# A change to a kernel

A Trainium2 kernel in Tile for eight cores. Each change is traced through the code before it is run; then its result is given, and at the end why.

## The reference

~~~python
import jax, jax.numpy as jnp
from jax import lax
import numpy as np
D_MODEL = 1024
BATCH = 1
SEQ = 1024
DEPTH = 1
D_PLE = 256
RWKV_WIDTH = D_MODEL // 2
HEAD_SIZE = 64
N_HEADS = RWKV_WIDTH // HEAD_SIZE
POOL_WIDTH = D_MODEL - RWKV_WIDTH
POOL_WINDOWS = (2, 4, 8, 16)
N_POOL_GROUPS = len(POOL_WINDOWS)
POOL_GROUP = POOL_WIDTH // N_POOL_GROUPS
DECAY_LORA = 64
AAA_LORA = 64
GATE_LORA = 128
RWKV_SPLITS = (RWKV_WIDTH, 2 * RWKV_WIDTH, 3 * RWKV_WIDTH, 3 * RWKV_WIDTH + DECAY_LORA, 3 * RWKV_WIDTH + DECAY_LORA + AAA_LORA)
RWKV_IN = 3 * RWKV_WIDTH + DECAY_LORA + AAA_LORA + GATE_LORA
IN_WIDTH = RWKV_IN + POOL_WIDTH
D_FF = -(-8 * D_MODEL // (3 * 256)) * 256
ALPHA = (2.0 * DEPTH) ** 0.25
BETA = (8.0 * DEPTH) ** -0.25
LN_EPS = 1e-5
GN_EPS = 1e-5 * HEAD_SIZE
kernel_name = 'hybrid_rwkv7_pool_deepnorm'
def layer_norm(x, g, b, eps=LN_EPS):
    xf = x.astype(jnp.float32)
    mu = jnp.mean(xf, axis=-1, keepdims=True)
    var = jnp.mean(jnp.square(xf - mu), axis=-1, keepdims=True)
    return ((xf - mu) * lax.rsqrt(var + eps) * g + b).astype(x.dtype)
def token_shift(z):
    return jnp.pad(z, ((0, 0), (1, 0), (0, 0)))[:, :-1]
def wkv7(r, w, k, v, a, b):
    B_, T_, H_, N_ = r.shape
    def step(S, inp):
        r_t, w_t, k_t, v_t, a_t, b_t = inp
        Sa = jnp.einsum('bhvk,bhk->bhv', S, a_t)
        S = S * w_t[:, :, None, :] + Sa[..., None] * b_t[:, :, None, :] + v_t[..., None] * k_t[:, :, None, :]
        y = jnp.einsum('bhvk,bhk->bhv', S, r_t)
        return S, y
    xs = tuple(jnp.moveaxis(t, 1, 0) for t in (r, w, k, v, a, b))
    S0 = jnp.zeros((B_, H_, N_, N_), jnp.float32)
    _, ys = lax.scan(step, S0, xs)
    return jnp.moveaxis(ys, 0, 1)
def rwkv7_time_mix(z, mu, w0, wl_up, a0, al_up, gl_up, k_k, k_a, r_k, lnx_g, lnx_b):
    B_, T_, _ = z.shape
    f32 = jnp.float32
    zs = z + (token_shift(z) - z) * mu
    r, k, v, wd, ad, gd = jnp.split(zs, RWKV_SPLITS, axis=-1)
    w_log = -jax.nn.softplus(-(w0 + jnp.tanh(wd) @ wl_up)) - 0.5
    decay = jnp.exp(-jnp.exp(w_log.astype(f32)))
    a = jax.nn.sigmoid(a0 + ad @ al_up)
    g = jax.nn.sigmoid(gd) @ gl_up
    def heads(t):
        return t.astype(f32).reshape(B_, T_, N_HEADS, HEAD_SIZE)
    kk = heads(k * k_k)
    kk = kk / jnp.maximum(jnp.sqrt(jnp.sum(kk * kk, axis=-1, keepdims=True)), 1e-12)
    k2 = k * (1.0 + (a - 1.0) * k_a)
    rh, kh, vh, ah = heads(r), heads(k2), heads(v), heads(a)
    y = wkv7(rh, heads(decay), kh, vh, -kk, kk * ah)
    m = jnp.mean(y, axis=-1, keepdims=True)
    var = jnp.mean(jnp.square(y - m), axis=-1, keepdims=True)
    y = (y - m) * lax.rsqrt(var + GN_EPS) * lnx_g.reshape(N_HEADS, HEAD_SIZE) + lnx_b.reshape(N_HEADS, HEAD_SIZE)
    y = y + jnp.sum(rh * kh * r_k, axis=-1, keepdims=True) * vh
    y = y.reshape(B_, T_, RWKV_WIDTH) * g.astype(f32)
    return y.astype(z.dtype)
def multiscale_pool(u, pool_w, pool_scale):
    B_, T_, _ = u.shape
    f32 = jnp.float32
    uf = u.astype(f32).reshape(B_, T_, N_POOL_GROUPS, POOL_GROUP)
    c = jnp.cumsum(uf, axis=1)
    pos = jnp.arange(1, T_ + 1, dtype=f32)
    outs = []
    for j, W in enumerate(POOL_WINDOWS):
        cj = c[:, :, j]
        c_prev = jnp.pad(cj, ((0, 0), (W, 0), (0, 0)))[:, :T_]
        cnt = jnp.minimum(pos, float(W))
        outs.append((cj - c_prev) / cnt[None, :, None] - uf[:, :, j])
    d = jnp.stack(outs, axis=2)
    y = jnp.einsum('btgc,gcd->btgd', d, pool_w.astype(f32)).reshape(B_, T_, POOL_WIDTH)
    return (y * pool_scale.astype(f32)).astype(u.dtype)
def setup_float32(seed: int = 0) -> dict:
    key = jax.random.key(0)
    ks = jax.random.split(key, 32)
    f32 = jnp.float32
    L, D = DEPTH, D_MODEL
    def nrm(k, shape, scale):
        return jax.random.normal(k, shape, f32) * scale
    lin = jnp.linspace(0.0, 1.0, RWKV_WIDTH, dtype=f32)
    return {
        'x': nrm(ks[0], (BATCH, SEQ, D), 1.0),
        'p': nrm(ks[1], (L, BATCH, SEQ, D_PLE), 1.0),
        'ln_in_g': 1.0 + nrm(ks[2], (D,), 0.02),
        'ln_in_b': nrm(ks[3], (D,), 0.02),
        'w_in': nrm(ks[4], (L, D, IN_WIDTH), D ** -0.5),
        'mu_shift': jax.random.uniform(ks[5], (L, RWKV_IN), f32),
        'w0': (-6.0 + 5.0 * lin ** 0.85)[None, :] + nrm(ks[6], (L, RWKV_WIDTH), 0.1),
        'wl_up': nrm(ks[7], (L, DECAY_LORA, RWKV_WIDTH), 0.1 * DECAY_LORA ** -0.5),
        'a0': nrm(ks[8], (L, RWKV_WIDTH), 0.1),
        'al_up': nrm(ks[9], (L, AAA_LORA, RWKV_WIDTH), 0.1 * AAA_LORA ** -0.5),
        'gl_up': nrm(ks[10], (L, GATE_LORA, RWKV_WIDTH), GATE_LORA ** -0.5),
        'k_k': 0.85 + nrm(ks[11], (L, RWKV_WIDTH), 0.05),
        'k_a': 1.0 + nrm(ks[12], (L, RWKV_WIDTH), 0.05),
        'r_k': nrm(ks[13], (L, N_HEADS, HEAD_SIZE), 0.1),
        'lnx_g': 1.0 + nrm(ks[14], (L, RWKV_WIDTH), 0.02),
        'lnx_b': nrm(ks[15], (L, RWKV_WIDTH), 0.02),
        'pool_w': nrm(ks[16], (L, N_POOL_GROUPS, POOL_GROUP, POOL_GROUP), POOL_GROUP ** -0.5),
        'pool_scale': 1.0 + nrm(ks[17], (L, POOL_WIDTH), 0.1),
        'w_out': nrm(ks[18], (L, D, D), BETA * D ** -0.5),
        'ln1_g': 1.0 + nrm(ks[19], (L, D), 0.02),
        'ln1_b': nrm(ks[20], (L, D), 0.02),
        'ffn_gate': nrm(ks[21], (L, D, D_FF), D ** -0.5),
        'ffn_up': nrm(ks[22], (L, D, D_FF), D ** -0.5),
        'ffn_down': nrm(ks[23], (L, D_FF, D), BETA * D_FF ** -0.5),
        'pl_proj': nrm(ks[24], (L, D_PLE, D), BETA * D_PLE ** -0.5),
        'pl_gate': nrm(ks[25], (L, D, D), D ** -0.5),
        'ln2_g': 1.0 + nrm(ks[26], (L, D), 0.02),
        'ln2_b': nrm(ks[27], (L, D), 0.02),
    }
def reference_float32(x, p, ln_in_g, ln_in_b, w_in, mu_shift, w0, wl_up, a0, al_up, gl_up, k_k, k_a, r_k,
              lnx_g, lnx_b, pool_w, pool_scale, w_out, ln1_g, ln1_b, ffn_gate, ffn_up, ffn_down,
              pl_proj, pl_gate, ln2_g, ln2_b):
    h = layer_norm(x, ln_in_g, ln_in_b)
    for i in range(DEPTH):
        z = h @ w_in[i]
        z_rwkv, u = z[..., :RWKV_IN], z[..., RWKV_IN:]
        y_a = rwkv7_time_mix(z_rwkv, mu_shift[i], w0[i], wl_up[i], a0[i], al_up[i], gl_up[i],
                             k_k[i], k_a[i], r_k[i], lnx_g[i], lnx_b[i])
        y_b = multiscale_pool(u, pool_w[i], pool_scale[i])
        mix = jnp.concatenate([y_a, y_b], axis=-1) @ w_out[i]
        h = layer_norm(ALPHA * h + mix, ln1_g[i], ln1_b[i])
        f = (jax.nn.silu(h @ ffn_gate[i]) * (h @ ffn_up[i])) @ ffn_down[i]
        e = jax.nn.sigmoid(h @ pl_gate[i]) * (p[i] @ pl_proj[i])
        h = layer_norm(ALPHA * h + f + e, ln2_g[i], ln2_b[i])
    return h
_drawn_inputs = setup_float32
def setup_float32(seed=0):
    import zlib
    import numpy as np
    out = dict(_drawn_inputs(seed))
    spreads = {}
    factors = {'ln_in_b': 2.889,
     'wl_up': 8.0,
     'a0': 7.12,
     'al_up': 7.602,
     'k_k': 8.0,
     'k_a': 6.015,
     'lnx_g': 22.424,
     'lnx_b': 22.735,
     'ln1_g': 2.8,
     'ln1_b': 2.901,
     'ln2_g': 7.852,
     'ln2_b': 8.736,
     'pool_scale': 2.856}
    for name, (base, spread) in spreads.items():
        noise = np.random.default_rng([zlib.crc32(name.encode()), seed]).standard_normal(out[name].shape)
        drawn = base * np.exp(spread * noise) if base else spread * noise
        out[name] = __import__('jax').numpy.asarray(drawn.astype(out[name].dtype))
    for name, factor in factors.items():
        out[name] = (out[name] * factor).astype(out[name].dtype)
    return out
def setup_inputs():
    return {k: jnp.asarray(v).astype(jnp.bfloat16) for k, v in setup_float32(0).items()}
def reference(**inputs):
    out = reference_float32(**{k: v.astype(jnp.float32) for k, v in inputs.items()})
    return jax.tree.map(lambda v: v.astype(jnp.bfloat16), out)
~~~

## The kernel

This version passes the check below. Parts that the changes do not touch are left out, as marked.

~~~python
import ml_dtypes
import numpy as np
import concourse.bass as bass
from concourse import mybir
from concourse.kernels.custom_comms.mesh import tile_mesh_alltoall_device
from concourse.libnrt import PhysicalAddress, get_dma_mask_from_physical, logical_to_physical_core_id
from contextlib import ExitStack
AF = mybir.ActivationFunctionType
OP = mybir.AluOpType
BF = mybir.dt.bfloat16
F32 = mybir.dt.float32
ALL = ("core_a", "core_b", "hbm")
GROUPS = [list(range(8))]
CDEC = float(np.exp(-0.5))
ALPHA = float(2.0 ** 0.25)
LN_EPS = 1e-5
GN_EPS = 1e-5 * 64
NFF = 22
LEVELS = (2, 4, 8, 16, 32)
WIDE = ("ident", "rst", "up_s", "up_i", "cen", "ones")
HALF = ("id64", "us64", "u1", "l2", "l4", "l8", "l16", "l32")
KO = (0, 4, 1, 5, 2, 6, 3, 7)
# ... lines 23 to 43 left out
    def upper(b):
        return ((s // (2 * b)) == (t // (2 * b))) & ((t // b) % 2 == 1) & ((s // b) % 2 == 0)
# ... lines 46 to 71 left out
def kernel(tc, ins, outs):
    nc = tc.nc
    out = outs[0]
    V, A, G, PE, SP = nc.vector, nc.scalar, nc.gpsimd, nc.tensor, nc.sync
# ... lines 76 to 79 left out
    NT = tab.shape[1]
# ... lines 81 to 84 left out
    def cm(h, j):
        return (j // 2) * 4 + h * 2 + (j % 2)
    with ExitStack() as top:
# ... lines 88 to 92 left out
        masks = cp.tile([128, NT], BF, name="masks")
        wz = cp.tile([128, 512], BF, name="wz")
        V.memset(wz[:], 0.5)
        def warm(n, t):
            for _ in range(n):
                PE.matmul(t, lhsT=wz[:, 0:128], rhs=wz[:, 0:t.shape[-1]], start=True, stop=True)
        def mk(n):
            if n in WIDE:
                o = WIDE.index(n) * 128
                return masks[:, o:o + 128]
            o = len(WIDE) * 128 + HALF.index(n) * 64
            return masks[:, o:o + 64]
        ident = mk("ident")
        A.preload_act_table_set("natural_log_exp_and_others")
        xo = f1.tile([128, 1024], BF, name="xo")
        SP.dma_start(out=xo[:, 0:512], in_=ins["x"][0, :, 0:512])
        A.dma_start(out=xo[:, 512:1024], in_=ins["x"][0, :, 512:1024])
        vrA = f1.tile([18, 128], BF, name="vrA")
        A.dma_start(out=vrA[0:8, :], in_=ins["ln_in_g"].rearrange("(k p) -> k p", p=128))
        SP.dma_start(out=vrA[8:16, :], in_=ins["ln_in_b"].rearrange("(k p) -> k p", p=128))
        G.dma_start(out=masks[:, 0:256], in_=tab_d[:, 0:256])
        G.dma_start(out=masks[:, 256:NT], in_=tab_d[:, 256:NT])
        A.dma_start(out=vrA[16:18, :], in_=ins["mu_shift"][0, 1536:1792].rearrange("(j c) -> j c", j=2))
        wsl = f1.tile([128, 8, 448], BF, name="wsl")
# ... lines 117 to 121 left out
        mub = f1.tile([128, 1, 64], BF, name="mub")
        for i_, o_ in ((0, 512),):
            SP.dma_start(out=mub[:, i_, :], in_=ins["mu_shift"][0:1, bass.ds(pid * 64 + o_, 64)].to_broadcast([128, 64]))
        wsh = f1.tile([128, 1, 8, 64], BF, name="wsh")
        vrB = f1.tile([10, 128], BF, name="vrB")
        vrC = fa.tile([20, 128], BF, name="vrC")
        def dup(r, n):
            return vrB[r:r + n, :].rearrange("j (h c) -> j h c", h=2)
        wal = cp.tile([128, 64], BF, name="wal")
        G.dma_start(out=wal[0:64, :], in_=ins["wl_up"][0])
        G.dma_start(out=wal[64:128, :], in_=ins["al_up"][0])
        for r, nm in ((2, "w0"), (3, "a0"), (4, "k_k")):
            G.dma_start(out=dup(r, 1), in_=ins[nm][0:1, :].unsqueeze(1).to_broadcast([1, 2, 64]))
        G.dma_start(out=dup(5, 1), in_=ins["k_a"][0:1, :].unsqueeze(1).to_broadcast([1, 2, 64]))
        G.dma_start(out=dup(6, 1), in_=ins["r_k"][0, 0:1, :].unsqueeze(1).to_broadcast([1, 2, 64]))
# ... lines 137 to 142 left out
        glt = cp.tile([128, 64], BF, name="glt")
        lgx = cp.tile([128, 64], BF, name="lgx")
        lbx = cp.tile([128, 64], BF, name="lbx")
        bandt = cp.tile([128, 4, 128], BF, name="bandt")
        edget = cp.tile([128, 2, 4, 16], BF, name="edget")
        vecA = cp.tile([128, 18], F32, name="vecA")
        derl = cp.tile([128, 2], F32, name="derl")
        vec = cp.tile([128, 30], F32, name="vec")
        der = cp.tile([128, 16], F32, name="der")
        ybT = cp.tile([128, 4, 128], BF, name="ybT")
        ycat = cp.tile([128, 8, 64], BF, name="ycat")
        ysend = cp.tile([128, 8, 64], BF, name="ysend")
        pin = cp.tile([128, 256], BF, name="pin")
        plp = cp.tile([128, 2, 1024], BF, name="plp")
        hTo = cp.tile([128, 8, 130], BF, name="hTo")
        G.memset(hTo[:, :, 0:2], 0.0)
        hTa = cp.tile([128, 8, 128], BF, name="hTa")
        zs = cp.tile([128, 3, 2, 256], BF, name="zs")
        lgg = cp.tile([128, 8, 64], BF, name="lgg")
        bvg = cp.tile([128, 8, 64], BF, name="bvg")
        epsg = cp.tile([128, 1], F32, name="epsg")
        V.memset(epsg[:], GN_EPS)
        epsl = cp.tile([128, 1], F32, name="epsl")
        V.memset(epsl[:], LN_EPS)
        ln15 = cp.tile([128, 1], F32, name="ln15")
        V.memset(ln15[:], 15.0 * float(np.log(2.0)))
        rst = fa.tile([128, 4, 128], BF, name="rst")
        G.tensor_copy(out=rst[:], in_=mk("rst").unsqueeze(1).to_broadcast([128, 4, 128]))
        def ln_stats(halves, pool, tagp):
            st = pool.tile([128, 2, 6], F32, name=tagp + "st")
            mv = pool.tile([128, 2], F32, name=tagp + "mv")
            rs = pool.tile([128, 1], F32, name=tagp + "rs")
            nb = pool.tile([128, 1], F32, name=tagp + "nb")
            for q in range(2):
                V.bn_stats(out=st[:, q, :], in_=halves[q])
            V.bn_aggr(out=mv[:], in_=st[:])
            A.activation(rs[:], mv[:, 1:2], AF.Ln, bias=epsl[:])
            A.activation(rs[:], rs[:], AF.Exp, scale=-0.5)
            V.scalar_tensor_tensor(out=nb[:], in0=mv[:, 0:1], scalar=-1.0, in1=rs[:], op0=OP.mult, op1=OP.mult)
            return rs, nb
# ... lines 183 to 197 left out
        hTe = [f1.tile([128, 8, 4, 130], BF, name="hTe%d" % i) for i in range(2)]
        lsend = f1.tile([128, 2, 130], BF, name="lsend")
        lg = fa.tile([128, 8, 2, 130], BF, name="lg")
        pm = top.enter_context(tc.psum_pool(name="pm", bufs=1))
        def bank(shape, dt=F32, nm="b"):
            return pm.tile(shape, dt, name=nm, tag="ps", bufs=6)
        def bank2(shape, dt=F32, nm="c"):
            return pm.tile(shape, dt, name=nm, tag="psq", bufs=2)
        UN = {"k": (256, 8), "r": (320, 7), "v": (384, 9)}
        zp = {n: bank([128, 2, 256], F32, "z" + n) for n in UN}
        ACTE, PEE, DVEE = mybir.EngineType.Activation, mybir.EngineType.PE, mybir.EngineType.DVE
        zwarm = zp["v"][:].rearrange("p a b -> p (a b)")
        with tc.manual_schedule(engines={ACTE, PEE, DVEE}):
# ... lines 211 to 215 left out
            xh = f1.tile([128, 1024], BF, name="xh")
# ... lines 217 to 225 left out
            t1l = f1.tile([128, 2, 128], F32, name="t1l")
# ... lines 227 to 237 left out
            def vrows(r_, n_, o_):
                vps = bank2([128, 32], BF, "vps2")
                PE.transpose(vps[:, 0:n_], r_[:], ident[0:n_, 0:n_])
                V.tensor_copy(out=vec[:, o_:o_ + n_], in_=vps[:, 0:n_])
# ... lines 242 to 248 left out
        PLE = mybir.EngineType.Pool
        order = ExitStack()
        order.enter_context(tc.manual_schedule(engines={PLE}))
        wu = wp.tile([128, 8, 512], BF, name="wu", offset=16384 + 67584)
# ... lines 253 to 263 left out
        wout = wp.tile([128, 8, 1024], BF, name="wout", offset=0)
        gate = [wp.tile([128, 8, 1408], BF, name="gate%d" % i, offset=16384 + i * 22528) for i in range(2)]
        up = [wp.tile([128, 8, 1408], BF, name="up0", offset=16384 + 45056)]
        seed = hTe[1][0:1, 0, 0, 2:3]
        hTl = cp.tile([128, 8, 32], BF, name="hTl")
        G.tensor_copy(out=wout[0:1, 0, 0:1], in_=seed)
        G.tensor_copy(out=gate[0][0:1, 0, :].rearrange("p (q c) -> p q c", q=2)[:, :, 0], in_=hTe[1][0:1, 0, 0, 2:4])
        G.tensor_copy(out=up[0][0:1, 0, :].rearrange("p (q c) -> p q c", q=2)[:, :, 0], in_=hTe[1][0:1, 0, 0, 2:4])
        poolw = cp.tile([128, 4, 128], BF, name="poolw")
        G.tensor_copy(out=poolw[0:1, 0, 0:1], in_=seed)
        G.tensor_copy(out=glt[0:1, 0:1], in_=seed)
        G.tensor_copy(out=lgx[0:1, 0:1], in_=seed)
        G.tensor_copy(out=lbx[0:1, 0:1], in_=seed)
        G.tensor_copy(out=bandt[0:1, 0, 0:1], in_=seed)
        G.tensor_copy(out=edget[0:1, 0, 0, 0:1], in_=seed)
        G.tensor_copy(out=pin[0:1, 0:1], in_=seed)
        G.tensor_copy(out=plp[0:1, 0, 0:1], in_=seed)
        G.tensor_copy(out=gate[1][0:1, 0, 0:1], in_=seed)
        SP.dma_start(out=wu[:], in_=winv[:, :, 1792:2304])
        def halo(piece):
            V.tensor_copy(out=hTe[piece][:, 1:8, :, 1], in_=hTe[piece][:, 0:7, :, 129])
        def zmm(n, piece, which=(0, 1), ks=range(4)):
            col = UN[n][0]
            taps = 2 if n == "k" else 1
            for tap in which[:taps]:
                for k in ks:
                    kk_ = piece * 4 + k
                    lt = wsl[:, kk_, col:col + 64] if tap == 0 else wsh[:, 0, kk_, :]
                    for q in range(2):
                        for h in range(2):
                            c0 = q * 4 + h * 2
                            PE.matmul(zp[n][64 * h:64 * h + 64, q, :], lhsT=lt, rhs=hTe[piece][:, c0:c0 + 2, k, 2 - tap:130 - tap], start=(piece == 0 and tap == 0 and k == 0 and q == 0), stop=(piece == 1 and tap == taps - 1 and k == 3 and q == 1))
        E32 = ("thw", "cs", "nrm", "csm")
        def ta(shape, dt, nm):
            if nm in ("sq", "rn", "rk"):
                return fa.tile(shape, dt, name=nm, tag="e16", bufs=2)
            if nm in E32:
                return fa.tile(shape, dt, name=nm, tag="e32", bufs=4)
            return fa.tile(shape, dt, name=nm)
# ... lines 303 to 330 left out
        def c4(t):
            return t[:].rearrange("p (a b) -> p a b", a=4)
        t1s = {}
        t2s = {}
        def shift_a(n):
            vi = UN[n][1]
            ps = zp[n]
            t1s[n] = t1 = fa.tile([128, 2, 256], F32, name="t1", tag="t1", bufs=1)
            t2s[n] = t_ = fa.tile([128, 2, 256], BF, name="t2", tag="t2", bufs=1)
            G.memset(t_[0:64, 0, 0:1], 0.0)
            A.activation(t1[:], ps[:], AF.Identity, scale=der[:, vi:vi + 1])
        def shift_b(n):
            vi = UN[n][1]
            ps, t_ = zp[n], t2s[n]
            A.activation(t_[:, :, 1:256], ps[:, :, 0:255], AF.Identity, scale=vec[:, vi:vi + 1])
            A.activation(t_[64:128, :, 0], ps[0:64, :, 255], AF.Identity, scale=vec[0:64, vi:vi + 1])
            A.activation(t_[0:64, 1, 0:1], ps[64:128, 0, 255:256], AF.Identity, scale=vec[64:128, vi:vi + 1])
        def shift_g(n):
            u = list(UN).index(n)
            G.tensor_tensor(out=zs[:, u], in0=t1s[n][:], in1=t2s[n][:], op=OP.add)
        R2 = (slice(0, 64), slice(64, 128))
        def half(n, k):
            return mk(n).unsqueeze(1).to_broadcast([128, k, 64])
        LTd = ta([128, 8, 64], BF, "LTd")
        LTo = ta([64, 8, 64], BF, "LTo")
        U = fa.tile([128, 8, 64], BF, name="U", tag="U", bufs=2)
        M = fa.tile([128, 8, 64], BF, name="M", tag="M", bufs=2)
        bks = {}
        def bscores(jp):
            bks[jp] = bk = [bank([128, 2, 128]) for _ in range(2)]
            for m in range(2):
                for h in range(2):
                    j = jp * 2 + m
                    hs = R2[h]
                    PE.matmul(bk[h][0:64, m, 0:128], lhsT=bn[hs, j, 0:64], rhs=aq[hs, j, 0, :], start=True, stop=True)
                    PE.matmul(bk[h][64:128, m, 0:64], lhsT=bn[hs, j, 64:128], rhs=aq[hs, j, 0, 64:128], start=True, stop=True)
        def bevac(jp):
            gs = slice(jp * 4, jp * 4 + 4)
            for h in range(2):
                c0 = cm(h, jp * 2)
                V.tensor_tensor(out=LTd[:, c0:c0 + 2, :], in0=bks[jp][h][:, :, 0:64], in1=half("us64", 2), op=OP.mult)
            V.tensor_tensor(out=LTd[:, gs, :], in0=LTd[:, gs, :], in1=half("id64", 4), op=OP.add)
            V.tensor_tensor(out=U[:, gs, :], in0=LTd[:, gs, :], in1=half("u1", 4), op=OP.mult)
            ps = bank2([128, 4, 64])
            for i in range(4):
                for r in R2:
                    PE.matmul(ps[r, i, :], lhsT=U[r, jp * 4 + i, :], rhs=mk("id64")[r, :], start=True, stop=True)
            A.copy(M[:, gs, :], ps[:])
        uT = cp.tile([128, 2, 512], BF, name="uT")
        ups = {}
        def umm(ks):
            if 0 in ks:
                ups[0] = bank2([128, 512], F32, "ups")
            for k in ks:
                PE.matmul(ups[0][:], lhsT=hTo[:, k, 2:130], rhs=wu[:, k, :], start=(k == 0), stop=(k == 7))
        def uhalo():
            ups[1] = bank([128, 512], F32, "uph")
            for a in range(2):
                for j in range(4):
                    PE.matmul(ups[1][32 * j:32 * j + 32, :], lhsT=hTl[:, 2 * j + a, :], rhs=wu[:, 2 * j + a, :], start=(a == 0), stop=(a == 1), tile_position=(0, 32 * j))
        with tc.manual_schedule(engines={ACTE, PEE, DVEE}):
# ... lines 392 to 420 left out
                V.tensor_copy(out=e64[:].rearrange("p (q h m) -> p q h m", q=2, h=2)[:, :, h, :], in_=csm[64 * h:64 * h + 64, :, 127:128].rearrange("p (q m) o -> p q (m o)", q=2))
            V.tensor_tensor(out=e64[:], in0=e64[:], in1=mid64[:, 1:9], op=OP.add)
            kz = zp["k"][:].rearrange("p a b -> p (a b)")
            A.activation(kk[:], kz, AF.Identity, scale=vec[:, 4:5])
            V.tensor_tensor(out=sq[:], in0=kk[:], in1=kk[:], op=OP.mult)
            V.tensor_tensor(out=k2[:], in0=k2[:], in1=kz, op=OP.mult)
            psn = bank2([128, 512], F32, "psn")
            PE.matmul(psn[:], lhsT=mk("ones"), rhs=sq[:], start=True, stop=True)
            zmm("v", 0, ks=(2, 3))
            zmm("v", 1)
            for i in range(2):
                G.tensor_copy(out=hTl[:, i * 4:i * 4 + 4, :], in_=hTe[i][:, bass.ds(prev, 1), :, 98:130].rearrange("p r k t -> p (r k) t"))
            G.tensor_scalar(out=sgd[:], in0=sgd[:], scalar1=0.5, scalar2=0.5, op0=OP.mult, op1=OP.add)
            A.activation(eqx[:, :, 0], cs[:, :, 63], AF.Exp, scale=CDEC)
            A.activation(ek[:], csm[:], AF.Exp, scale=CDEC)
            A.activation(eqx[:, :, 1:129], csm[:], AF.Exp, scale=-CDEC)
            shift_a("r")
            QS = (slice(0, 256), slice(256, 512))
            for qs in QS:
                V.tensor_scalar(out=nrm[:, qs], in0=psn[:, qs], scalar1=1e-24, scalar2=None, op0=OP.max)
            for qs in QS:
                A.activation(nrm[:, qs], nrm[:, qs], AF.Ln, scale=float(2.0 ** 30))
                A.activation(rn[:, qs], nrm[:, qs], AF.Exp, bias=ln15[:], scale=-0.5)
            V.tensor_tensor(out=c4(ane), in0=c4(ane), in1=ek[:], op=OP.mult)
            for q in range(2):
                qs = QS[q]
                js = slice(q * 2, q * 2 + 2)
                V.tensor_tensor(out=kkn[:, qs], in0=kk[:, qs], in1=rn[:, qs], op=OP.mult)
                V.tensor_tensor(out=aq[:, js, 0, :], in0=c4(kkn)[:, js], in1=eqx[:, js, 0:128], op=OP.mult)
                V.tensor_tensor(out=bn[:, js], in0=c4(kkn)[:, js], in1=c4(ane)[:, js], op=OP.mult)
            A.activation(f64[:], e64[:], AF.Exp, scale=-CDEC)
            bscores(0)
            umm(range(2))
            bscores(1)
            for h in range(2):
                A.copy(ff[64 * h:64 * h + 64, :].rearrange("p (q m) -> p q m", q=2), f64[:].rearrange("p (q h m) -> p q h m", q=2, h=2)[:, :, h, :])
            umm(range(2, 4))
            shift_b("r")
            bevac(0)
            umm(range(4, 6))
            bevac(1)
            for jp in range(2):
                for h in range(2):
                    c0 = cm(h, jp * 2)
                    A.copy(LTo[:, c0:c0 + 2, :], bks[jp][h][0:64, :, 64:128])
        shift_g("r")
        G.tensor_tensor(out=aq[:, :, 1, :], in0=rz.rearrange("p (a b) -> p a b", a=4), in1=eqx[:, :, 1:129], op=OP.mult)
        G.tensor_tensor(out=kt[:], in0=c4(k2), in1=ek[:], op=OP.mult)
        bc = {}
        def bc_load(nm, pool, **kw):
            t = pool.tile([128, 1024], BF, name="bc_" + nm, **kw)
            if nm.startswith("ln1"):
                G.tensor_copy(out=t[0:1, 0:1], in_=ycat[0:1, 0, 0:1])
            SP.dma_start(out=t[:], in_=ins[nm][0].unsqueeze(0).to_broadcast([128, 1024]))
            bc[nm] = t
        gv = ins["ffn_gate"][0].rearrange("(k p) c -> p k c", p=128)
        uv = ins["ffn_up"][0].rearrange("(k p) c -> p k c", p=128)
        def w_load(wt, src, q):
            SP.dma_start(out=wt[q // 2][:, :, (q % 2) * 704:(q % 2) * 704 + 704], in_=src[:, :, q * 704:q * 704 + 704])
        def w_part(wt, src, lo, hi, k0=0, k1=8):
            SP.dma_start(out=wt[1][:, k0:k1, lo:hi], in_=src[:, k0:k1, 1408 + lo:1408 + hi])
        SP.dma_start(out=poolw[:], in_=ins["pool_w"][0].rearrange("g c d -> c g d"))
        SP.dma_start(out=wout[:], in_=ins["w_out"][0].rearrange("(k p) c -> p k c", p=128))
        SP.dma_start(out=glt[:], in_=ins["gl_up"][0])
        SP.dma_start(out=lgx[:], in_=ins["lnx_g"][0:1, :].to_broadcast([128, 64]))
        SP.dma_start(out=lbx[:], in_=ins["lnx_b"][0:1, :].to_broadcast([128, 64]))
        SP.dma_start(out=bandt[:].rearrange("p g t -> p (g t)"), in_=band_d[:, :])
        SP.dma_start(out=edget[:].rearrange("p a g t -> p (a g t)"), in_=edge_d[bass.ds(pid * 128, 128), :])
        w_load(gate, gv, 0)
        w_load(up, uv, 0)
        w_load(gate, gv, 1)
        w_load(up, uv, 1)
        SP.dma_start(out=pin[:], in_=ins["p"][0, 0])
        SP.dma_start(out=plp[:], in_=ins["pl_proj"][0].rearrange("(k p) c -> p k c", p=128))
        w_part(gate, gv, 0, 256, 0, 2)
        f1s.close()
        f2 = fbs.enter_context(tc.sbuf_pool(name="frontb", bufs=1, reuse_waits="tile"))
        def t2(shape, dt, nm):
            return f2.tile(shape, dt, name=nm)
        QbT = t2([128, 8, 128], BF, "QbT")
        AkT = t2([128, 8, 128], BF, "AkT")
        QkT = t2([128, 8, 128], BF, "QkT")
        U6 = t2([128, 8, 128], BF, "U6")
        vtok = t2([128, 8, 64], BF, "vtok")
        vcen = t2([128, 8, 64], BF, "vcen")
        ktok = t2([128, 8, 64], BF, "ktok")
        btok = t2([128, 8, 64], BF, "btok")
        ga = t2([128, 8, 2, 64], BF, "ga")
        gtok = t2([128, 8, 64], BF, "gtok")
        bon = t2([128, 8], F32, "bon")
        PT = t2([128, 8, 64], BF, "PT")
        QhT = t2([128, 8, 128], BF, "QhT")
        ones = t2([128, 1], BF, "ones")
        kh = ta([128, 4, 128], BF, "kh")
        bh = ta([128, 4, 128], BF, "bh")
        up_s = mk("up_s").unsqueeze(1)
        up_i = mk("up_i").unsqueeze(1)
        G.memset(U6[64:128, :, 0:64], 0.0)
        G.memset(ones[:], 1.0)
        dF = fa.tile([64, 8, 64], F32, name="dF", tag="e32", bufs=4)
        G.tensor_tensor(out=dF[:], in0=ident[0:64, 0:64].unsqueeze(1).to_broadcast([64, 8, 64]), in1=f64[:].unsqueeze(2).to_broadcast([64, 8, 64]), op=OP.mult)
        def level(M, U, b, f1_, f2_, f3_, fpe):
            last = b == 32
            X = fa.tile([128, 8, 64], BF, name="X", tag="X", bufs=2)
            M2 = fa.tile([128, 8, 64], BF, name="M2", tag="M", bufs=2)
            U2 = U6 if last else fa.tile([128, 8, 64], BF, name="U2", tag="U", bufs=2)
            for g in range(2):
                gs = slice(g * 4, g * 4 + 4)
                ps = bank([128, 4, 64])
                for i in range(4):
                    for r in R2:
                        PE.matmul(ps[r, i, :], lhsT=LTd[r, g * 4 + i, :], rhs=M[r, g * 4 + i, :], start=True, stop=True)
                V.tensor_tensor(out=X[:, gs, :], in0=ps[:], in1=half("l%d" % b, 4), op=OP.mult)
            fpe()
            f1_()
            for g in range(2):
                gs = slice(g * 4, g * 4 + 4)
                ps = bank([128, 4, 64])
                for i in range(4):
                    for r in R2[:1] if last else R2:
                        PE.matmul(ps[r, i, :], lhsT=U[r, g * 4 + i, :], rhs=X[r, g * 4 + i, :], start=True, stop=True)
                if last:
                    A.copy(M2[0:64, gs, :], ps[0:64])
                else:
                    A.copy(M2[:, gs, :], ps[:])
                ps = bank([128, 4, 64])
                for i in range(4):
                    for r in R2:
                        PE.matmul(ps[r, i, :], lhsT=X[r, g * 4 + i, :], rhs=U[r, g * 4 + i, :], start=True, stop=True)
                cpy = (lambda o, i: V.tensor_copy(out=o, in_=i)) if g == 0 else A.copy
                if last:
                    for r in R2:
                        cpy(U2[r, gs, r], ps[r])
                else:
                    cpy(U2[:, gs, :], ps[:])
                if g == 0:
                    f2_()
            f3_()
            return M2, U2
        def none():
            pass
        kb = {}
        def kscores(jp, h):
            kb[jp, h] = bk = bank2([128, 2, 256])
            for m in range(2):
                j = jp * 2 + m
                PE.matmul(bk[:, m, :], lhsT=kt[R2[h], j, :], rhs=aq[R2[h], j, :, :].rearrange("p a b -> p (a b)"), start=True, stop=True)
        def amask(jp, h):
            c0 = cm(h, jp * 2)
            V.tensor_tensor(out=AkT[:, c0:c0 + 2, :], in0=kb[jp, h][:, :, 0:128], in1=up_s.to_broadcast([128, 2, 128]), op=OP.mult)
        def qmask(jp, h):
            c0 = cm(h, jp * 2)
            A.copy(QkT[:, c0:c0 + 2, :], kb[jp, h][:, :, 128:256])
            G.tensor_tensor(out=QkT[:, c0:c0 + 2, :], in0=QkT[:, c0:c0 + 2, :], in1=up_i.to_broadcast([128, 2, 128]), op=OP.mult)
        qb = {}
        def qscores(jp, h):
            qb[jp, h] = bk = bank2([128, 2, 128])
            for m in range(2):
                j = jp * 2 + m
                PE.matmul(bk[:, m, :], lhsT=bn[R2[h], j, :], rhs=aq[R2[h], j, 1, :], start=True, stop=True)
        def bmask(jp, h):
            c0 = cm(h, jp * 2)
            V.tensor_tensor(out=QbT[:, c0:c0 + 2, :], in0=qb[jp, h][:], in1=up_i.to_broadcast([128, 2, 128]), op=OP.mult)
# ... lines 584 to 590 left out
            def evac(q, cpy=A.copy):
                cpy(dst[:, q * 4:q * 4 + 4, :].rearrange("p (h m) c -> p m h c", h=2), ps[:, 2 * q:2 * q + 2, :].rearrange("p m (h c) -> p m h c", h=2))
# ... lines 593 to 597 left out
        def gatep():
            psg = bank([128, 8, 64])
            for c in range(8):
                PE.matmul(psg[:, c, :], lhsT=sgd[:, c, :], rhs=glt[:], start=True, stop=True)
            A.copy(gtok[:], psg[:])
        def bonus():
            for h in range(2):
                psb = bank([128, 8])
                for j in range(4):
                    c = cm(h, j)
                    PE.matmul(psb[:, c:c + 1], lhsT=rk[R2[h], j * 128:(j + 1) * 128], rhs=ones[R2[h], :], start=True, stop=True)
                A.copy(bon[:].rearrange("p (q h m) -> p q h m", q=2, h=2)[:, :, h], psb[:].rearrange("p (q h m) -> p q h m", q=2, h=2)[:, :, h])
# ... lines 610 to 612 left out
        if True:
            def vshift():
                shift_b("v")
                shift_g("v")
            M, U = level(M, U, 2, none, none, lambda: (umm(range(6, 8)), shift_a("v"), A.copy(uT[:, 0, :], ups[0][:]), V.scalar_tensor_tensor(out=rk[:], in0=rz, scalar=vec[:, 6:7], in1=k2[:], op0=OP.mult, op1=OP.mult)), lambda: (vrows(vrC, 20, 10), totok(aq[:, :, 0, :], ga[:, :, 1, :])))
# ... lines 618 to 620 left out
            M, U = level(M, U, 4, lambda: V.tensor_copy(out=uT[:, 1, :], in_=ups[1][:]), lambda: amask(0, 0), lambda: (qmask(0, 0), vshift()), lambda: (uhalo(), kscores(0, 0)))
# ... lines 622 to 625 left out
            M, U = level(M, U, 8, lambda: bmask(0, 0), lambda: amask(0, 1), lambda: (qmask(0, 1), gatep()), lambda: (kscores(0, 1), qscores(0, 0)))
            M, U = level(M, U, 16, lambda: bmask(0, 1), lambda: amask(1, 0), lambda: (qmask(1, 0), totok(vz4, vcen[:], True)), lambda: (kscores(1, 0), qscores(0, 1)))
            M, U = level(M, U, 32, lambda: bmask(1, 0), none, none, lambda: (kscores(1, 1), qscores(1, 0)))
            G.tensor_tensor(out=lgg[:], in0=gtok[:], in1=lgx[:].unsqueeze(1).to_broadcast([128, 8, 64]), op=OP.mult)
            dT = t2([128, 4, 128], BF, "dT")
            def pool_band():
                psd = bank([128, 4, 128], F32, "psd")
                for g in range(4):
                    PE.matmul(psd[:, g, :], lhsT=uT[:, 0, g * 128:g * 128 + 128], rhs=bandt[:, g, :], start=(g == 0), stop=False)
                for g in range(4):
                    PE.matmul(psd[:, g, 0:16], lhsT=uT[:, 1, g * 128:g * 128 + 128], rhs=edget[:, 1, g, :], start=False, stop=(g == 3))
                return psd
            cols = ((0, 512), (512, 768), (768, 1024))
            def hmix(n):
                lo, hi = cols[n]
                mix.append((bank if n < 2 else bank2)([128, hi - lo], F32, "mixp"))
                for k in range(lo // 128, hi // 128):
                    PE.matmul(mix[n][:, k * 128 - lo:k * 128 - lo + 128], lhsT=hTa[:, k, :], rhs=ident, start=(k * 128 == lo), stop=False)
            mix = []
            X = fa.tile([128, 8, 64], BF, name="X6", tag="X", bufs=2)
# ... lines 646 to 691 left out
            def pmap(g):
                gs = slice(max(g * 4, 1), g * 4 + 4)
                psp = bank([64, 4, 64])
                for c in range(gs.start, gs.stop):
                    PE.matmul(psp[:, c - g * 4, :], lhsT=ua[:, c, 1, :], rhs=btok[:, c, :], start=True, stop=True)
                V.tensor_tensor(out=PT[0:64, gs], in0=psp[:, gs.start - g * 4:4], in1=dF[:, gs], op=OP.add)
            def qhat(cs_):
                ps = bank([64, 4, 128], F32, "qh")
                for i, c in enumerate(cs_):
                    h, j = (c % 4) // 2, (c // 4) * 2 + c % 2
                    PE.matmul(ps[:, i, :], lhsT=ua[:, c, 1, :], rhs=QbT[:, c, :], start=True, stop=False)
                    PE.matmul(ps[:, i, :], lhsT=ident[:, R2[h]], rhs=aq[:, j, 1, :], start=False, stop=True)
                A.copy(QhT[0:64, cs_.start:cs_.stop, :], ps[:, 0:len(cs_), :])
            ssq = t2([128, 8], F32, "ssq")
            ysq = fa.tile([128, 8, 64], F32, name="ysq", tag="e32", bufs=4)
            yc = fa.tile([128, 8, 64], BF, name="yc", tag="e16", bufs=2)
            psos = {}
            def gn_square(lo, hi):
                if hi - lo == 1:
                    A.activation(ysq[:, lo], psos[lo][:, 0], AF.Square, accum_out=ssq[:, lo:hi])
                else:
                    A.activation(ysq[:, lo:hi], psos[lo][:], AF.Square)
            def gn_sum(lo, hi):
                V.tensor_reduce(out=ssq[:, lo:hi], in_=ysq[:, lo:hi], axis=mybir.AxisListType.X, op=OP.add)
            def gn_rs(lo, hi):
                A.activation(ssq[:, lo:hi], ssq[:, lo:hi], AF.Ln, bias=epsg[:], scale=1.0 / 64)
                A.activation(ssq[:, lo:hi], ssq[:, lo:hi], AF.Exp, scale=-0.5)
            def gn_gain(lo, hi):
                V.tensor_tensor(out=yc[:, lo:hi], in0=psos[lo][:], in1=lgg[:, lo:hi], op=OP.mult)
            def gn_out(e, lo, hi, between=None):
                e.tensor_tensor(out=yc[:, lo:hi], in0=yc[:, lo:hi], in1=ssq[:, lo:hi].unsqueeze(2).to_broadcast([128, hi - lo, 64]), op=OP.mult)
                if between:
                    between()
                e.tensor_tensor(out=ysend[:, lo:hi], in0=yc[:, lo:hi], in1=bvg[:, lo:hi], op=OP.add)
            Ss = {}
            psq = {}
            def base(c):
                if c < 7:
                    psq[c] = bank2([128, 64], F32, "psq")
                    PE.matmul(psq[c][:], lhsT=ktok[:, c:c + 2, :].rearrange("p a b -> p (a b)"), rhs=vcen[:, c, :], start=True, stop=False)
                    PE.matmul(psq[c][:], lhsT=btok[:, c:c + 2, :].rearrange("p a b -> p (a b)"), rhs=ua[:, c, 0, :], start=False, stop=(c == 0))
            def state(c):
                Ss[c] = Sn = f2.tile([128, 64], BF, name="S", tag="S", bufs=7)
                if c:
                    PE.matmul(psq[c][:], lhsT=PT[:, c:c + 2, :].rearrange("p a b -> p (a b)"), rhs=Ss[c - 1][:], start=False, stop=True)
                V.tensor_copy(out=Sn[:], in_=psq[c][:])
                if c:
                    base(c + 1)
            def opart(lo, hi):
                pso = (bank2 if lo == 7 else bank)([128, hi - lo, 64], F32, "pso")
                psos[lo] = pso
                for c in range(lo, hi):
                    PE.matmul(pso[:, c - lo, :], lhsT=QkT[:, c, :], rhs=vcen[:, c, :], start=(c == lo), stop=False)
                    PE.matmul(pso[:, c - lo, :], lhsT=QbT[:, c, :], rhs=ua[:, c, 0, :], start=False, stop=False)
            def spart(c, lo, hi):
                PE.matmul(psos[lo][:, c - lo, :], lhsT=QhT[:, c, :], rhs=Ss[c - 1][:], start=False, stop=(c == hi - 1))
            def ymix(k):
                for n, (lo, hi) in enumerate(cols):
                    PE.matmul(mix[n][:], lhsT=ybT[:, k, :], rhs=wout[:, 4 + k, lo:hi], start=False, stop=False)
# ... lines 751 to 754 left out
            state(0)
            pmap(0)
            base(1)
            hmix(0)
            A.copy(dT[:], psd[:])
            state(1)
            pmap(1)
            state(2)
            qhat(range(1, 4))
            hmix(1)
            state(3)
            psy = bank([128, 4, 128], F32, "psy")
            for g in range(4):
                PE.matmul(psy[:, g, :], lhsT=poolw[:, g, :], rhs=dT[:, g, :], start=True, stop=True)
            def yb(gs):
                for g in gs:
                    A.activation(ybT[:, g, :], psy[:, g, :], AF.Identity, scale=vec[:, 10 + g:11 + g])
            opart(0, 4)
            for c in range(1, 4):
                spart(c, 0, 4)
            yb(range(2))
            gn_square(0, 4)
            state(4)
            qhat(range(4, 6))
            state(5)
            gn_sum(0, 4)
            yb(range(2, 3))
            qhat(range(6, 8))
            gn_rs(0, 4)
            state(6)
            gn_gain(0, 4)
            opart(4, 6)
            spart(4, 4, 6)
            spart(5, 4, 6)
            opart(6, 7)
            spart(6, 6, 7)
            gn_square(4, 6)
            gn_sum(4, 6)
            gn_square(6, 7)
            gn_out(G, 0, 4)
            opart(7, 8)
            spart(7, 7, 8)
            hmix(2)
            ymix(0)
            ymix(1)
            pps = bank2([128, 2, 128], BF, "ppT")
            for k in range(2):
                PE.transpose(pps[:, k, :], pin[:, k * 128:(k + 1) * 128], ident)
            pT = cp.tile([128, 2, 128], BF, name="pT")
            ymix(2)
            gn_gain(4, 6)
            gn_gain(6, 7)
            gn_square(7, 8)
            gn_gain(7, 8)
            gn_rs(4, 8)
            yb(range(3, 4))
            ymix(3)
            up.append(wp.tile([128, 8, 1408], BF, name="up1", offset=16384 + 67584))
            gn_out(V, 4, 8, lambda: G.tensor_copy(out=up[1][0:1, 0, 0:1], in_=yc[0:1, 4, 0:1]))
            A.copy(pT[:], pps[:])
            pqs = []
            def pproj(n):
                pqs.append(bank2([128, 512], F32, "ppp"))
                warm(2 * n, pqs[n][:])
                for k in range(2):
                    PE.matmul(pqs[n][:], lhsT=pT[:, k, :], rhs=plp[:, k, n * 512:n * 512 + 512], start=(k == 0), stop=(k == 1))
            pp = cp.tile([128, 1024], BF, name="pp")
            pproj(0)
            A.copy(pp[:, 0:512], pqs[0][:])
            yinc = ycc.remote_dma_broadcast_einops(ycat[:], ysend[:], remote_sem=ycc.sems[0], rearrange="R P S F -> S P R F")
            fbs.close()
            fas.close()
            for o_ in (512, 960):
                G.tensor_copy(out=up[1][0:1, 0, o_:o_ + 1], in_=ysend[0:1, 0, 0:1])
            G.tensor_copy(out=gate[1][0:1, 2, 0:1], in_=ysend[0:1, 0, 0:1])
            for o_ in (256, 1024):
                G.tensor_copy(out=gate[1][0:1, 0, o_:o_ + 1], in_=ysend[0:1, 0, 0:1])
            ycc.wait_inc(ycc.sems[0], yinc, acquire=[ycat[:]])
            yex.close()
        with tc.sbuf_pool(name="back", bufs=1, reuse_waits="tile") as bp:
            w_part(up, uv, 0, 512)
            w_part(gate, gv, 0, 256, 2, 8)
            for glo, ghi, lo, hi in ((256, 1024, 512, 960), (1024, 1408, 960, 1408)):
                w_part(gate, gv, glo, ghi)
                w_part(up, uv, lo, hi)
            down = bp.tile([128, NFF, 1024], BF, name="down")
            if True:
                yps = [bank([128, 2, 128], BF, "yps") for _ in range(2)]
                yaT = bp.tile([128, 4, 128], BF, name="yaT")
                for k in range(4):
                    PE.transpose(yps[k // 2][:, k % 2, :], ycat[:, 2 * k:2 * k + 2, :].rearrange("p a b -> p (a b)"), ident)
                V.tensor_copy(out=yaT[:, 0:2], in_=yps[0][:])
                A.copy(yaT[:, 2:4], yps[1][:])
                for n, (lo, hi) in enumerate(cols):
                    for k in range(4):
                        PE.matmul(mix[n][:], lhsT=yaT[:, k, :], rhs=wout[:, k, lo:hi], start=False, stop=(k == 3))
                bc_load("ln1_g", bp)
                bc_load("ln1_b", bp)
                plg = wp.tile([128, 8, 1024], BF, name="plg", offset=0)
                SP.dma_start(out=plg[:], in_=ins["pl_gate"][0].rearrange("(k p) c -> p k c", p=128))
                x1 = bp.tile([128, 1024], BF, name="x1", tag="x1", bufs=1)
                st1 = bp.tile([128, 3, 6], F32, name="st1")
                mv1 = bp.tile([128, 2], F32, name="mv1")
                rs1 = bp.tile([128, 1], F32, name="rs1")
                nb1 = bp.tile([128, 1], F32, name="nb1")
                for n in range(3):
                    V.bn_stats(out=st1[:, n, :], in_=mix[n][:])
                V.bn_aggr(out=mv1[:], in_=st1[:])
                A.activation(rs1[:], mv1[:, 1:2], AF.Ln, bias=epsl[:])
                A.activation(rs1[:], rs1[:], AF.Exp, scale=-0.5)
                V.scalar_tensor_tensor(out=nb1[:], in0=mv1[:, 0:1], scalar=-1.0, in1=rs1[:], op0=OP.mult, op1=OP.mult)
                for lo, hi in ((0, 256), (256, 512)):
                    V.tensor_scalar(out=x1[:, lo:hi], in0=mix[0][:, lo:hi], scalar1=mv1[:, 0:1], scalar2=rs1[:], op0=OP.subtract, op1=OP.mult)
                    A.activation(x1[:, 512 + lo:512 + hi], mix[1][:, lo:hi] if lo < 256 else mix[2][:], AF.Identity, bias=nb1[:], scale=rs1[:])
                G.tensor_copy(out=down[0:1, 0, :].rearrange("p (q c) -> p q c", q=2)[:, :, 0], in_=x1[0:1, 0:2])
                for f, c in ((11, 0), (11, 512), (17, 512), (20, 512)):
                    G.tensor_copy(out=down[0:1, f, c:c + 1], in_=x1[0:1, 0:1])
                dv = ins["ffn_down"][0].rearrange("(k p) c -> p k c", p=128)
                cuts = ((0, 512), (512, 896), (896, 1024))
                for f0, f1_ in ((0, 11), (11, 22)):
                    SP.dma_start(out=down[:, f0:f1_, 0:512], in_=dv[:, f0:f1_, 0:512])
                for f0, f1_ in ((0, 11), (11, 17), (17, 20), (20, 22)):
                    SP.dma_start(out=down[:, f0:f1_, 512:1024], in_=dv[:, f0:f1_, 512:1024])
                h1T = bp.tile([128, 8, 128], BF, name="h1T")
                pproj(1)
                transpose_affine(x1, h1T, vec, 14, 22, KO, (0, 1, 2, 3))
                A.copy(pp[:, 512:1024], pqs[1][:])
                hb = bp.tile([128, 1024], BF, name="hb")
                G.tensor_tensor(out=hb[:], in0=x1[:], in1=bc["ln1_g"][:], op=OP.mult)
                G.tensor_tensor(out=hb[:], in0=hb[:], in1=bc["ln1_b"][:], op=OP.add)
                fT = bp.tile([128, NFF, 128], BF, name="fT")
                for b in range(6):
                    nb_ = min(4, NFF - 4 * b)
                    pg = bank([128, nb_, 128], F32, "pg")
                    pu = bank([128, nb_, 128], F32, "pu")
                    for wt, ps in ((gate, pg), (up, pu)):
                        first = b == 0 and wt is gate
                        for i, k in [(i, k) for k in KO for i in range(nb_)] if first else [(i, k) for i in range(nb_) for k in range(8)]:
                            f = 4 * b + i
                            PE.matmul(ps[:, i, :], lhsT=wt[f // 11][:, k, (f % 11) * 128:(f % 11) * 128 + 128], rhs=h1T[:, k, :], start=(i == 0 and k == 0) if first else (k == 0), stop=(i == nb_ - 1 and k == KO[-1]) if first else (k == 7))
                    sl = bp.tile([128, 4, 128], BF, name="sl", tag="sl", bufs=2)
                    A.activation(sl[:, 0:nb_, :], pg[:], AF.Silu)
                    V.tensor_tensor(out=fT[:, 4 * b:4 * b + nb_, :], in0=sl[:, 0:nb_, :], in1=pu[:], op=OP.mult)
                ee = bp.tile([128, 1024], F32, name="ee", tag="ee", bufs=1)
                for n in range(2):
                    ns = slice(n * 512, n * 512 + 512)
                    ps = bank([128, 512], F32, "plps")
                    for k in range(8):
                        PE.matmul(ps[:], lhsT=h1T[:, k, :], rhs=plg[:, k, ns], start=(k == 0), stop=(k == 7))
                    A.activation(ee[:, ns], ps[:], AF.Tanh, scale=0.5)
                    V.tensor_scalar(out=ee[:, ns], in0=ee[:, ns], scalar1=0.5, scalar2=0.5, op0=OP.mult, op1=OP.add)
                    V.tensor_tensor(out=ee[:, ns], in0=ee[:, ns], in1=pp[:, ns], op=OP.mult)
                    V.scalar_tensor_tensor(out=ee[:, ns], in0=hb[:, ns], scalar=ALPHA, in1=ee[:, ns], op0=OP.mult, op1=OP.add)
                clo = cuts[2][0]
                eeb = bp.tile([128, 1024 - clo], BF, name="eeb")
                V.tensor_copy(out=eeb[:], in_=ee[:, clo:1024])
# ... lines 911 to 914 left out
                h2 = bp.tile([128, 1024], F32, name="h2")
                st = bp.tile([128, 3, 6], F32, name="l2st")
                mv = bp.tile([128, 2], F32, name="l2mv")
                rs = bp.tile([128, 1], F32, name="l2rs")
                nb = bp.tile([128, 1], F32, name="l2nb")
# ... lines 920 to 931 left out
                ob = [wp.tile([128, hi - lo], BF, name="ob%d" % lo, offset=16384 + 16384 + 4096 + 2 * lo) for lo, hi in outs_]
                every = [wp.tile([128, 8, hi - lo], BF, name="every%d" % lo, offset=16384 + 16 * lo) for lo, hi in outs_]
                xh2 = bp.tile([128, 1024], BF, name="xh2", tag="x1", bufs=1)
# ... lines 935 to 957 left out
                        def put(n, side):
                            lo, hi = outs_[n]
                            if side < 0:
                                A.dma_start(out=out[0, 0:128, lo:hi], in_=ob[n][:])
                                return
                            rs_ = sides[side]
                            here = every[n][:, rs_.start:rs_.stop, :]
                            cc.wait_inc(cc.sems[2 * n + side], incs[side], acquire=[here])
                            SP.dma_start(out=out[0, rs_.start * 128:rs_.stop * 128, lo:hi].rearrange("(r p) f -> p r f", p=128), in_=here)
# ... lines 967 to 969 left out
~~~

## The check

Each version is built for the chip and then run in the instruction-level simulator with its race detector on. The run must end, and the outputs must be finite and agree with the reference within bounds. A version can fail by a data race, a semaphore race, a deadlock, NaN or inf, wrong values, a read of memory that it has not written, or a refusal by the build. The simulator fills memory that was never written with NaN and refuses most reads of bytes that still belong to an earlier tile. Tile gives a tile its slot at its first write; tiles of one tag take their slots in the order in which the code first writes them, while other ready work may be reordered; a deadlock over slots is found when the kernel is built. The race detector takes semaphore waits and drains, with what follows from them, as order. Queue order serves between TensorE's matmuls and transposes, except in the row-tile case below; on another engine it does not order a compute instruction's write after an earlier compute instruction's read, whatever the distance. It also counts as data races, when nothing orders them, two engines on one PSUM bank and 32-partition quadrant, reads included; two matmuls from different row tiles of one tiling mode into one bank and quadrant; and two Pool instructions in which different Q7 cores both read or both write the same 16 partitions, the cores being counted from each operand's start partition. A wait on an engine's compute instruction covers its earlier compute instructions. Most reads of SBUF or PSUM bytes last written under another tensor's name are refused, padding included.

## Change 1, to the kernel above

~~~diff
--- before.py
+++ after.py
@@ -492,7 +492,7 @@
         w_load(up, uv, 1)
         SP.dma_start(out=pin[:], in_=ins["p"][0, 0])
         SP.dma_start(out=plp[:], in_=ins["pl_proj"][0].rearrange("(k p) c -> p k c", p=128))
-        w_part(gate, gv, 0, 256, 0, 2)
+        w_part(gate, gv, 0, 256, 0, 4)
         f1s.close()
         f2 = fbs.enter_context(tc.sbuf_pool(name="frontb", bufs=1, reuse_waits="tile"))
         def t2(shape, dt, nm):
@@ -826,14 +826,14 @@
             fas.close()
             for o_ in (512, 960):
                 G.tensor_copy(out=up[1][0:1, 0, o_:o_ + 1], in_=ysend[0:1, 0, 0:1])
-            G.tensor_copy(out=gate[1][0:1, 2, 0:1], in_=ysend[0:1, 0, 0:1])
+            G.tensor_copy(out=gate[1][0:1, 4, 0:1], in_=ysend[0:1, 0, 0:1])
             for o_ in (256, 1024):
                 G.tensor_copy(out=gate[1][0:1, 0, o_:o_ + 1], in_=ysend[0:1, 0, 0:1])
             ycc.wait_inc(ycc.sems[0], yinc, acquire=[ycat[:]])
             yex.close()
         with tc.sbuf_pool(name="back", bufs=1, reuse_waits="tile") as bp:
             w_part(up, uv, 0, 512)
-            w_part(gate, gv, 0, 256, 2, 8)
+            w_part(gate, gv, 0, 256, 4, 8)
             for glo, ghi, lo, hi in ((256, 1024, 512, 960), (1024, 1408, 960, 1408)):
                 w_part(gate, gv, glo, ghi)
                 w_part(up, uv, lo, hi)
~~~

### Trace

1. The diff, hunk by hunk.
 - Hunk 1: the early `w_part(gate, gv, 0, 256, 0, 2)` becomes `0, 4`. The SP DMA now writes `gate[1][:, 0:4, 0:256]` from `gv[:, 0:4, 1408:1664]`.
 - Hunk 2: the one-element Pool seed on `gate[1]` moves from row 2, column 0 to row 4, column 0.
 - Hunk 3: the late load shrinks from rows 2 to 8 to rows 4 to 8, columns 0:256. No semaphore, tag, PSUM bank or tile shape changes.

2. Coverage of `gate[1]`, shape [128, 8, 1408]. Early: rows 0-3, columns 0:256. Late: rows 4-7, columns 0:256. The loop then runs `w_part(gate, gv, 256, 1024)` and `(1024, 1408)`, rows 0-7. The union is 8 x 1408 with no gap and no overlap. Source and destination use the same `k0:k1` and `1408 + lo`, so values agree. The largest source column is 1408 + 1408 = 2816 = 22 x 128, in bounds.

3. Addresses. `gate[1]` sits at 16384 + 22528 = 38912 in `wp` and is 8 x 1408 x 2 = 22528 bytes, ending at 61440. `up0` starts at 16384 + 45056 = 61440. `wu` starts at 16384 + 67584 = 83968. Rows 2-3, columns 0:256 occupy bytes 5632-6143 and 8448-8959 within the tile. Does another `wp` tile share them while the early DMA runs? `wout` is 0-16384 and `gate[0]` 16384-38912; neither reaches them. `plg` at 0 is 16384 long. `every` and `ob` overlay this region only at the end, after the matmuls have read the gate.

4. Could something else still own the extra rows at the early point, such as an input tile from an earlier pool? `gate[1]` gets its place at its first write, `G.tensor_copy(out=gate[1][0:1, 0, 0:1], in_=seed)`, before any of these loads. The offset covers the whole tile, so whatever release applied to rows 0-1 applied to the tile and not to single rows. The early DMA already wrote rows 0-1 of it; rows 2-3 belong to the same claimed tile.

5. Order of the seeds against the DMAs. The first seed touches row 0, column 0, which the early DMA overwrites: a write after write that Tile tracks and waits for. The moved seed writes partition 0, row 4, column 0. Under the old position, row 2 would now lie within the early DMA's region and would corrupt it: column 0 of row 2 would hold `ysend` data. The diff moved it to row 4, outside rows 0-3, and the late load of rows 4-7 overwrites it. The other seeds at row 0, columns 256 and 1024, lie outside columns 0:256 and are covered by the loop's loads.

6. Does the moved seed carry the same purpose? It makes the late DMA depend on a Pool write that depends on `ysend`; that the late load follows the sending comes from the seed's place behind the send in Pool's `manual_schedule`. Row 4, column 0 is the first element of the late destination, so the dependency still attaches. The early DMA of rows 2-3 no longer has that hold. Is any correctness need tied to it? Its source is the input `ffn_gate`, read only, and its destination has no reader before the FFN matmuls.

7. Overlap by flat ranges. The early region spans row 0 column 0 to row 3 column 255; the seeds at row 0, columns 256 and 1024, lie inside that span but not in its elements. With rows 0-1 the span already included column 256 and column 1024 of row 0, so a tracker by span would merely add a wait. The new seed at element 5632 lies past the early span's end, 3 x 1408 + 256 = 4480. A wait on an SP DMA issued long before cannot form a cycle, since that DMA waits on the first seed and nothing later.

8. DMA form. Destination [128, 4, 256] in SBUF: partition in dim 0, 512-byte runs, 4 per partition. The outer dimension 128 gives k = 16 engines, so 8 x 4 = 32 runs each, far below the 65,535 descriptors the Trainium skill's DMA page allows. No dtype cast occurs: bf16 on both sides.

9. Readers. The FFN loop uses `wt[f // 11][:, k, (f % 11) * 128 ...]`; first `gate[1]` use is f = 11 in batch b = 2, columns 0:128, all k. Each k is read from `gate[1]`: 0-3 from the early DMA, 4-7 from the late one. Both are writes to the same named tile, so Tile attaches waits for both. f = 12 ends at column 256; f = 13 starts the next part; f = 21 ends at 1408.

10. Timing on SP. The early DMA moves 256 KiB in place of 128 KiB, and the next SP issues are the late loads. The exchange between cores uses `ycc` with its own semaphore, and no DMA transpose is printed. The left-out lines do not name `gate[1]` rows in this change. More traffic alters time only.

11. Forecast. The riskiest new access is the early write of rows 2-3, no longer behind `ysend`; the line that closes it is the first seed, `G.tensor_copy(out=gate[1][0:1, 0, 0:1], in_=seed)`, which claims the whole tile, and the moved seed avoids those rows. A pass is expected.

Verdict before the run: it passes the check (chance of passing: 94 in 100).

### Result

The version passed the check.

## Why change 1 passed

A near version gave wrong values:

~~~text
AssertionError: relative error 6.246202e-02 > 2e-2
assert 0.06246201514894361 < 0.02
~~~

From that version to this one:

~~~diff
--- before.py
+++ after.py
@@ -827,5 +827,5 @@
             for o_ in (512, 960):
                 G.tensor_copy(out=up[1][0:1, 0, o_:o_ + 1], in_=ysend[0:1, 0, 0:1])
-            G.tensor_copy(out=gate[1][0:1, 2, 0:1], in_=ysend[0:1, 0, 0:1])
+            G.tensor_copy(out=gate[1][0:1, 4, 0:1], in_=ysend[0:1, 0, 0:1])
             for o_ in (256, 1024):
                 G.tensor_copy(out=gate[1][0:1, 0, o_:o_ + 1], in_=ysend[0:1, 0, 0:1])
~~~

The change could most easily have broken at the moved one-element Pool write on `gate[1]`. With `w_part(gate, gv, 0, 256, 0, 4)` the early DMA delivers rows 0 to 3, columns 0:256, and the late `w_part(gate, gv, 0, 256, 4, 8)` delivers rows 4 to 7. A seed on a weight element that is read is harmless only if a later load rewrites that element before the read. `G.tensor_copy(out=gate[1][0:1, 4, 0:1], in_=ysend[0:1, 0, 0:1])` hits row 4, column 0, which the late load rewrites.

The near version kept row 2. In program order its seed follows the early DMA, Tile keeps that write order, and no later load touches row 2, columns 0:256. One weight, partition 0, row 2, column 0, that is `ffn_gate` row 256, column 1408, stayed at a `ysend` value. It enters the f = 11 matmul, so one hidden column is wrong for every token, and `ffn_down` spreads it over all output columns. That is finite, and it is what carries the error past the bound, `relative error 6.246202e-02 > 2e-2`, since the seed line is the only difference between the two versions.

The deciding rule comes from the code: the last write before the FFN reads must be the weight load. The early rows 2 and 3 need no `ysend` order; the first seed and the early DMA write the same tile.

On a chip. No chip run of this version is shown, and a pass in the simulator leaves that open.

The trace in hindsight. The forecast was right. Step 5 decided it: it says the old position "would corrupt it" and that row 4 is overwritten by the late load, which is what the near run shows. Step 3 says "Rows 2-3, columns 0:256 occupy bytes 5632-6143 and 8448-8959". A row is 1408 x 2 = 2816 bytes, so row 2 starts at 5632 and row 3 at 8448, and each run is 512 bytes: these recount correctly. Step 7 says "The new seed at element 5632": 4 x 1408 = 5632, and 3 x 1408 + 256 = 4480, correct. Step 10's "the next SP issues are the late loads" leaves the left-out lines unseen. Step 3 is false where it says that `every` and `ob` overlay this region. The output has 1024 columns, so `every` ends by 16384 + 16 x 1024 = 32768 and `ob` by 36864 + 2 x 1024 = 38912, where `gate[1]` starts; both lie over `gate[0]`, which leaves the verdict as it was. The pass settles the doubt about releasing rows 2 and 3 early.

To carry over. When the split between an early and a late load of one tile moves, check that every one-element seed written after the early load still lies in elements which a later load rewrites.
